# A change to a kernel

A Trainium2 kernel in Tile. Each change is traced through the code before it is run; then its result is given, and at the end why.

## The inputs

From the reference program:

~~~python
D_MODEL = 1024
BATCH = 1
SEQ = 512
DEPTH = 2
DEC_BATCH = 8
DEC_SEQ = 8
PAST_LEN = 2048
PAGE_SIZE = 128
N_A = DEPTH // 2
N_B = DEPTH - N_A
CONV_K = 31
FFN_CONV_K = 3
D_FF = 2816
N_HEADS = 16
N_KV_HEADS = 4
HEAD_DIM = 64
GROUP = N_HEADS // N_KV_HEADS
WINDOW = 128
N_BUCKETS = 32
MAX_DISTANCE = 128
PLE_DIM = 256
EPS = 1e-6
SCALE = HEAD_DIM ** -0.5
NEG = -1e30
kernel_name = "yoco_conformer_swa_sink_decoder_step"
_drawn_inputs = setup_inputs
def setup_inputs(seed: int = 0) -> dict:
    key = jax.random.key(seed)
    ks = iter(jax.random.split(key, 48))
    def nrm(shape, scale):
        return jax.random.normal(next(ks), shape, jnp.float32) * scale
    def gain(shape):
        return 1.0 + nrm(shape, 0.05)
    D, F = D_MODEL, D_FF
    QD = N_HEADS * HEAD_DIM
    KD = N_KV_HEADS * HEAD_DIM
    WB = min(WINDOW, PAST_LEN)
    return {
        'x_prompt': nrm((BATCH, SEQ, D), 1.0),
        'x_sample': nrm((DEC_BATCH, DEC_SEQ, D), 1.0),
        'state_conv': nrm((N_A, DEC_BATCH, CONV_K - 1, D), 0.5),
        'state_ffn': nrm((DEPTH, DEC_BATCH, FFN_CONV_K - 1, 2 * F), 0.5),
        'cache_k': nrm((DEC_BATCH, WB, N_KV_HEADS, HEAD_DIM), 1.0),
        'cache_v': nrm((DEC_BATCH, WB, N_KV_HEADS, HEAD_DIM), 1.0),
        'p_prompt': nrm((DEPTH, BATCH, SEQ, PLE_DIM), 1.0),
        'p_sample': nrm((DEPTH, DEC_BATCH, DEC_SEQ, PLE_DIM), 1.0),
        'g_mix': gain((DEPTH, D)),
        'cm_w_pw1': nrm((N_A, D, 2 * D), D ** -0.5),
        'cm_b_pw1': nrm((N_A, 2 * D), 0.02),
        'cm_w_dw': nrm((N_A, CONV_K, D), CONV_K ** -0.5),
        'cm_b_dw': nrm((N_A, D), 0.02),
        'cm_ln_g': gain((N_A, D)),
        'cm_ln_b': nrm((N_A, D), 0.02),
        'cm_w_pw2': nrm((N_A, D, D), 0.5 * D ** -0.5),
        'cm_b_pw2': nrm((N_A, D), 0.02),
        'at_w_q': nrm((N_B, D, QD), D ** -0.5),
        'at_g_q': gain((N_B, HEAD_DIM)),
        'at_sinks': nrm((N_B, N_HEADS), 1.0),
        'at_w_o': nrm((N_B, QD, D), 0.5 * QD ** -0.5),
        'kv_g': gain((D,)),
        'kv_w_k': nrm((D, KD), D ** -0.5),
        'kv_w_v': nrm((D, KD), D ** -0.5),
        'kv_g_k': gain((HEAD_DIM,)),
        'rel_bias': nrm((N_BUCKETS, N_HEADS), 0.5),
        'g_ffn': gain((DEPTH, D)),
        'ffn_w_up': nrm((DEPTH, D, 2 * F), D ** -0.5),
        'ffn_w_dw': nrm((DEPTH, FFN_CONV_K, 2 * F), FFN_CONV_K ** -0.5),
        'ffn_b_dw': nrm((DEPTH, 2 * F), 0.02),
        'ffn_w_down': nrm((DEPTH, F, D), 0.5 * F ** -0.5),
        'g_ple': gain((DEPTH, D)),
        'ple_w_gate': nrm((DEPTH, D, D), D ** -0.5),
        'ple_w_proj': nrm((DEPTH, PLE_DIM, D), 0.5 * PLE_DIM ** -0.5),
    }
def setup_inputs(seed=0):
    import zlib
    import numpy as np
    out = dict(_drawn_inputs(seed))
    spreads = {}
    factors = {'cm_b_pw1': 2.672,
     'cm_b_dw': 4.489,
     'cm_ln_g': 3.011,
     'cm_ln_b': 8.0,
     'at_g_q': 8.0,
     'at_sinks': 24.988,
     'ffn_b_dw': 5.267,
     'g_ple': 23.325,
     'cm_b_pw2': 3.182}
    for name, (base, spread) in spreads.items():
        noise = np.random.default_rng([zlib.crc32(name.encode()), seed]).standard_normal(out[name].shape)
        drawn = base * np.exp(spread * noise) if base else spread * noise
        out[name] = __import__('jax').numpy.asarray(drawn.astype(out[name].dtype))
    for name, factor in factors.items():
        out[name] = (out[name] * factor).astype(out[name].dtype)
    return out
~~~

## The kernel

This version passes the check below. Parts that the changes do not touch are left out, as marked.

~~~python
from contextlib import ExitStack
import numpy as np
import concourse.bass as bass
import concourse.tile as tile
from concourse import mybir
from concourse.masks import make_identity
from concourse._compat import with_exitstack
F32 = mybir.dt.float32
F32R = mybir.dt.float32r
I32 = mybir.dt.int32
AF = mybir.ActivationFunctionType
ALU = mybir.AluOpType
PSUM = bass.MemoryType.PSUM
DRAM = bass.MemoryType.DRAM
P = 128
D = 1024
KD = D // P
F = 2816
NPAIR = F // P
SEQ, NB, NT = 512, 8, 8
CK = 31
CPE = (0, 0, 31, 0, 0, 31, 8, 8)
DGB = 7
PEAT = {4: 2, 7: 5}
UB = 5
EPS = 1e-6
SCALE = 64 ** -0.5
NEG = -1e30
MAGIC = 1597463007.0
PARTS = (0, 1)
PN = (256, 320)
PTB = ((0, 128), (0, 128, 192))
GROUPS = ((0, 1, 2, 3), (4, 5, 6, 7), (8, 9, 10, 11), (12, 13, 14, 15), (16, 17, 18, 19), (20, 21))
def part_cols(part):
    return [(0, 0, 128), (128, 128, 128)] + ([(256, 192, 64)] if part else [])
def ffn_order():
    seq, pend = [], []
    for p in range(NPAIR + 1):
        if p < NPAIR:
            seq.append(("A", p))
        ready = list(pend)
        if ready:
            seq.append(("DA", ready[0]))
        if p >= 1:
            seq.append(("B", p - 1))
            if ready:
                seq.append(("DB", ready[0]))
                pend.remove(ready[0])
            for gi, g in enumerate(GROUPS):
                if g[-1] == p - 1:
                    pend.append(gi)
    for g in pend:
        seq += [("DA", g), ("DB", g)]
    return seq
def chunk_list():
    L = []
    def cols(key, ph, name, l, c0):
        L.append((key, ph, (8, P), lambda a: a[name][l][:, c0:c0 + P].reshape(8, P, P).transpose(1, 0, 2)))
    def four(key, ph, name, l, c0):
        for hf in range(2):
            L.append((key + (hf,), ph, (4, 256), lambda a, hf=hf: (a[name] if l is None else a[name][l])[hf * 512:(hf + 1) * 512, c0:c0 + 256].reshape(4, P, 256).transpose(1, 0, 2)))
    def row(key, ph, name, l, k):
        L.append((key, ph, (1, D), lambda a: a[name][l][k * P:(k + 1) * P, None, :]))
    def ffn(l):
        for kind, i in ffn_order():
            if kind == "A":
                cols(("up", l, i, 0), "ffn", "ffn_w_up", l, i * P)
                cols(("up", l, i, 1), "ffn", "ffn_w_up", l, F + i * P)
            elif kind == "DA":
                for k in GROUPS[i]:
                    row(("dn", l, k), "ffn", "ffn_w_down", l, k)
        for c in range(4):
            four(("pg", l, c), "ffn", "ple_w_gate", l, c * 256)
# ... lines 74 to 90 left out
def column_list():
    v = lambda x: np.asarray(x).reshape(-1, P)
    twice = lambda x: np.tile(np.asarray(x).reshape(1, 64), (1, 2))
    L = []
    for n, key, i in (("g_mix0", "g_mix", 0), ("g_mix1", "g_mix", 1), ("kv_g", "kv_g", None), ("g_ffn0", "g_ffn", 0),
                      ("g_ffn1", "g_ffn", 1), ("g_ple0", "g_ple", 0), ("g_ple1", "g_ple", 1), ("ln_g", "cm_ln_g", 0),
                      ("ln_b", "cm_ln_b", 0), ("b_dw", "cm_b_dw", 0), ("b_pw2", "cm_b_pw2", 0)):
        L.append((n, 8, lambda a, key=key, i=i: v(a[key] if i is None else a[key][i])))
    L.append(("b_pw1", 16, lambda a: v(a["cm_b_pw1"])))
    L.append(("cw", 248, lambda a: v(a["cm_w_dw"])))
    L.append(("fw", 264, lambda a: v(a["ffn_w_dw"])))
    L.append(("fb", 88, lambda a: v(a["ffn_b_dw"])))
    L.append(("gq", 1, lambda a: twice(a["at_g_q"])))
    L.append(("gk", 1, lambda a: twice(a["kv_g_k"])))
    L.append(("sink", 16, lambda a: np.broadcast_to(a["at_sinks"].reshape(16, 1), (16, P))))
    L.append(("sinkc", 1, lambda a: np.repeat(a["at_sinks"].reshape(1, 16), 8, axis=1)))
    return L
NCOL = sum(n for _, n, _ in column_list())
class Trunk:
    def __init__(self, ctx, tc, a, o):
        self.ctx, self.tc, self.nc, self.a, self.o = ctx, tc, tc.nc, a, o
    def hi(self, out, in_):
        self.nc.scalar.copy(out=out, in_=in_)
    def lo(self, out, in_, hi):
        self.nc.vector.tensor_tensor(out=out, in0=in_, in1=hi.bitcast(F32), op=ALU.subtract)
    def bank(self, name="ps", st=False):
        if st:
            return self.stp.tile([P, 512], F32, tag="st", name=name)
        return self.mmp.tile([P, 512], F32, tag="mm", name=name)
    def mm3(self, out, wh, wl, xh, xl, start, stop):
        mm = self.nc.tensor.matmul
        mm(out, lhsT=wh, rhs=xh, start=start, stop=False)
        mm(out, lhsT=wh, rhs=xl, start=False, stop=False)
        mm(out, lhsT=wl, rhs=xh, start=False, stop=stop)
    def tr(self, out, in_):
        k = in_.shape[0]
        self.nc.tensor.transpose(out=out, in_=in_, identity=self.ident[:k, :k])
    def plan(self):
        self.chunks, self.index = chunk_list(), {}
        for i, c in enumerate(self.chunks):
            self.index[c[0]] = i
        self.loaded = {}
        self.next = 0
        self.live = [0, 0]
        self.cur_phase = None
    def ensure(self, upto, need=-1):
        nc = self.nc
        while self.next < len(self.chunks) and self.next <= upto:
            key, ph, shape, _ = self.chunks[self.next]
            if self.live[0] < self.wn:
                which = 0
            elif ph == self.cur_phase and self.live[1] < self.w2n[ph]:
                which = 1
            else:
# ... lines 145 to 147 left out
            raw = self.rawp.tile([P, 1024], F32, tag="raw", name="raw")
            nc.sync.dma_start(out=raw, in_=self.a["w"][self.next])
            pool = self.w2p if which else self.wp
            h = pool.tile([P, 1024], F32R, tag="wh", name="wh")
            l = pool.tile([P, 1024], F32R, tag="wl", name="wl")
# ... lines 153 to 158 left out
    def w(self, key):
        i = self.index[key]
        self.ensure(i + self.look, i)
        return self.loaded[key][:2]
    def done(self, *keys):
        for key in keys:
            self.live[self.loaded.pop(key)[2]] -= 1
    def phase(self, name, pool=None):
        self.cur_phase = name
        if self.w2n[name]:
            self.w2p = pool
    def rsqrt(self, ps, nb, mul, key):
        nc, sp = self.nc, self.smp
        v = sp.tile([P, nb], F32, tag="rs_v", name="rs_v")
        y = sp.tile([P, nb], F32, tag="rs_y", name="rs_y")
        t = sp.tile([P, nb], F32, tag="rs_t", name="rs_t")
# ... lines 175 to 183 left out
    def bcast_tok(self, y, part):
        nc = self.nc
        n = PN[part]
        dg = self.nmp.tile([P, 320], F32, tag="dg", name="dg")
        for b, (c0, t0, w) in enumerate(part_cols(part)):
            nc.vector.tensor_scalar(out=dg[:, c0:c0 + w], in0=self.ident[:, P - w:], scalar1=y[:, b:b + 1], scalar2=None, op0=ALU.mult)
        R = self.bank("R", st=True)
        nc.tensor.matmul(R[:, :n], lhsT=self.ones, rhs=dg[:, :n], start=True, stop=True)
        return R
    def colsum(self, tiles, part):
        nc = self.nc
        c = self.bank("col", st=True)
        for b, t0 in enumerate(PTB[part]):
            for i, t in enumerate(tiles):
                mm = nc.tensor.matmul(c[:, b:b + 1], lhsT=t[:, t0:t0 + P], rhs=self.ones[:, 0:1], start=i == 0, stop=i == len(tiles) - 1)
                if b + i == 0:
                    self.tc.keep_in_program_order(mm)
        return c
    def sq_acc(self, part, m):
        nc, n = self.nc, PN[part]
        if m == 0:
            self.ss[part] = self.nmp.tile([P, 320], F32, tag=f"ss{part}", name="ss", bufs=1)
            nc.scalar.activation(out=self.ss[part][:, :n], in_=self.h[part][:, 0], func=AF.Square)
            return
        t = self.nmp.tile([P, 320], F32, tag="sq", name="sq")
        nc.scalar.activation(out=t[:, :n], in_=self.h[part][:, m], func=AF.Square)
        nc.vector.tensor_tensor(out=self.ss[part][:, :n], in0=self.ss[part][:, :n], in1=t[:, :n], op=ALU.add)
    def norm_r(self, part):
        c = self.colsum([self.ss[part]], part)
        nb = len(PTB[part])
        y = self.rsqrt(c[:, :nb], nb, 1.0 / D, "n")
        return self.bcast_tok(y, part)
    def norm_apply(self, part, R, g):
        nc, n = self.nc, PN[part]
        hh, hl = self.hn[part]
        for k in range(KD):
            t = self.nmp.tile([P, 320], F32, tag="nt", name="nt")
            nc.vector.scalar_tensor_tensor(out=t[:, :n], in0=self.h[part][:, k], scalar=g[:, k:k + 1], in1=R[:, :n], op0=ALU.mult, op1=ALU.mult)
            self.hi(hh[:, k, 2:2 + n], t[:, :n])
            self.lo(hl[:, k, 2:2 + n], t[:, :n], hh[:, k, 2:2 + n])
    def norm(self, part, g):
        self.norm_apply(part, self.norm_r(part), g)
    def scaled(self, part, m, g):
        nc, n = self.nc, PN[part]
        hh, hl = (x[:, m, 2:2 + n] for x in self.hn[part])
        nc.scalar.mul(out=hh, in_=self.h[part][:, m], mul=g[:, m:m + 1])
        nc.vector.scalar_tensor_tensor(out=hl, in0=self.h[part][:, m], scalar=g[:, m:m + 1], in1=hh.bitcast(F32), op0=ALU.mult, op1=ALU.subtract)
    def rms_rows(self, part, c, pool, tag):
        nc, n = self.nc, PN[part]
        nb = len(PTB[part])
        R = self.bcast_tok(self.rsqrt(c[:, :nb], nb, 1.0 / D, "n"), part)
        r = pool.tile([P, n], F32, tag=f"{tag}{part}", name=tag, bufs=1)
        nc.scalar.copy(out=r, in_=R[:, :n])
        return r
    def sq_col(self, c, part, src, m):
        nc, n = self.nc, PN[part]
        t = self.nmp.tile([P, 320], F32, tag="sq", name="sq")
        nc.scalar.activation(out=t[:, :n], in_=src, func=AF.Square)
        if m == 0:
            nc.tensor.matmul(c[:, :len(PTB[part])], lhsT=self.ones, rhs=self.zero[:, :len(PTB[part])], start=True, stop=False)
        for b, t0 in enumerate(PTB[part]):
            nc.tensor.matmul(c[:, b:b + 1], lhsT=t[:, t0:t0 + P], rhs=self.ones[:, 0:1], start=False, stop=m == KD - 1 and b == len(PTB[part]) - 1)
    def hn_tail(self):
        for i in range(2):
            self.nc.gpsimd.tensor_copy(out=self.hn[1][i][:, :, 0:2], in_=self.hn[0][i][:, :, 256:258].bitcast(F32))
    def lin(self, out, wblk, part, c0=2, n=None, xs=None):
        n = PN[part] if n is None else n
        xh, xl = self.hn[part] if xs is None else xs
        K = len(wblk)
        for k, (wh, wl) in enumerate(wblk):
            self.mm3(out, wh, wl, xh[:, k, c0:c0 + n], xl[:, k, c0:c0 + n], k == 0, k == K - 1)
    def wcols(self, key):
        h, l = self.w(key)
        return [(h[:, k], l[:, k]) for k in range(8)]
    def wfour(self, key, mi):
        r = []
        for hf in range(2):
            h, l = self.w(key + (hf,))
            r += [(h[:, k, mi * P:(mi + 1) * P], l[:, k, mi * P:(mi + 1) * P]) for k in range(4)]
        return r
    def setup(self):
        nc, tc, ctx, a = self.nc, self.tc, self.ctx, self.a
        E = ctx.enter_context
        cp = E(tc.tile_pool(name="cp", bufs=1))
        self.cp = cp
        self.rawp = E(tc.tile_pool(name="rawp", bufs=3))
        self.wn = 4
        self.wp = E(tc.tile_pool(name="wp", bufs=self.wn))
        self.smp = E(tc.tile_pool(name="smp", bufs=2))
        self.nmp = E(tc.tile_pool(name="nmp", bufs=2))
        self.mmp = E(tc.tile_pool(name="mmp", bufs=6, space=PSUM))
        self.stp = E(tc.tile_pool(name="stp", bufs=2, space=PSUM))
        self.drp = E(tc.tile_pool(name="drp", bufs=1, space=DRAM))
        self.w2n = {"conv": 2, "ffn": 4, "att": 0}
        self.look = 4
        self.plan()
        self.ss = [None, None]
        self.ident = cp.tile([P, P], F32, name="ident")
        make_identity(nc, self.ident)
        self.ones = cp.tile([P, P], F32, name="ones")
        nc.vector.memset(self.ones, 1.0)
        self.mean = cp.tile([P, P], F32, name="mean")
        nc.vector.memset(self.mean, 1.0 / D)
        self.zero = cp.tile([P, 4], F32, name="zero")
        nc.vector.memset(self.zero, 0.0)
        self.half = cp.tile([P, 2], F32, name="half")
        nc.vector.memset(self.half, 0.0)
        nc.vector.memset(self.half[0:64, 0:1], 1.0)
        nc.vector.memset(self.half[64:128, 1:2], 1.0)
        self.h = [cp.tile([P, KD, PN[p]], F32, name=f"h{p}") for p in PARTS]
        self.hn = [[cp.tile([P, KD, 2 + PN[p]], F32R, name=f"hn{p}{i}") for i in range(2)] for p in PARTS]
        for i in range(2):
            nc.vector.memset(self.hn[0][i][:, :, 0:2].bitcast(F32), 0.0)
    def columns(self):
        nc, a = self.nc, self.a
        t = self.cp.tile([P, NCOL], F32, name="cols")
        nc.sync.dma_start(out=t, in_=a["cols"])
        self.col = {}
        r = 0
        for n, w, _ in column_list():
            self.col[n] = t[:, r:r + w]
            r += w
        self.gqs = self.cp.tile([P, 1], F32, name="gqs")
        nc.vector.tensor_scalar(out=self.gqs, in0=self.col["gq"], scalar1=SCALE, scalar2=None, op0=ALU.mult)
        self.gk, self.sink, self.sinkc = self.col["gk"], self.col["sink"], self.col["sinkc"]
    def fw_col(self, l, k, blk):
        c = (l * 3 + k) * 44 + blk
        return self.col["fw"][:, c:c + 1]
    def fb_col(self, l, blk):
        c = l * 44 + blk
        return self.col["fb"][:, c:c + 1]
    def load_x(self, part, m):
        self.nc.sync.dma_start(out=self.h[part][:, m:m + 4], in_=self.a[f"x{part}"][:, m:m + 4])
    def norm_x(self, part, sp):
        if part == 0:
            c = self.bank("xcol", st=True)
            for m in range(KD):
                self.scaled(part, m, self.col["g_mix0"])
                self.sq_col(c, part, self.h[part][:, m], m)
            self.Rx = self.rms_rows(part, c, sp, "Rx")
        else:
            for m in range(KD):
                self.sq_acc(part, m)
            self.norm(part, self.col["g_mix0"])
    def bias_table(self, sp):
        nc, a = self.nc, self.a
        tab = sp.tile([32, 16], F32, tag="tab", name="tab", bufs=1)
        nc.gpsimd.dma_start(out=tab, in_=a["rel_bias"])
        oh = sp.tile([32, 384], F32, tag="pst", name="oh")
        nc.gpsimd.dma_start(out=oh, in_=a["c_onehot"])
        ng = sp.tile([16, 384], F32, tag="pst", name="ng")
        nc.gpsimd.dma_start(out=ng, in_=a["c_neg"])
        ps = self.bank("bps", st=True)
        nc.tensor.matmul(ps[0:16, :384], lhsT=tab, rhs=oh, start=True, stop=True)
        nc.vector.tensor_tensor(out=ng, in0=ps[0:16, :384], in1=ng, op=ALU.add)
        self.d_bias = self.drp.tile([16, P, 383], F32, name="d_bias")
        nc.gpsimd.dma_start(out=self.d_bias, in_=ng[:, 0:383].unsqueeze(1).to_broadcast([16, P, 383]))
    def bias_rows(self, out, h0, nh, nq, ns):
        d = self.d_bias
        st = [[P * 383, nh], [382, nq]]
        if out.shape[0] == P and len(out.shape) == 3:
            st = st[::-1]
        self.nc.sync.dma_start(out=out, in_=bass.AP(tensor=d.tensor, offset=d.offset + h0 * P * 383 + 127, ap=st + [[1, ns]]))
    def proj(self, l, part, sp):
        nc, n = self.nc, PN[part]
        raw = sp.tile([P, 2, 320], F32, tag="praw", name="praw", bufs=1)
        self.tc.keep_in_program_order(nc.sync.dma_start(out=raw[:, :, :n], in_=self.a[f"p{part}"][l]))
        pT = [sp.tile([P, 2, n], F32R, tag=f"pT{i}", name="pT", bufs=1) for i in range(2)]
        self.hi(pT[0], raw[:, :, :n])
        self.lo(pT[1], raw[:, :, :n], pT[0])
        for m in range(KD):
            ps = self.bank("proj")
            wb = []
            for k in range(2):
                wh, wl = self.w(("proj", l, k))
                wb.append((wh[:, 0, m * P:(m + 1) * P], wl[:, 0, m * P:(m + 1) * P]))
            self.lin(ps[:, :n], wb, part, c0=0, xs=pT)
            if m % 2 == 0:
                st = sp.tile([P, 2, n], F32, tag="pst", name="pst")
            nc.scalar.copy(out=st[:, m % 2], in_=ps[:, :n])
            if m % 2:
                nc.sync.dma_start(out=self.d_pp[(l, part)][:, m - 1:m + 1], in_=st)
        if part:
            self.done(("proj", l, 0), ("proj", l, 1))
    def conv_stage(self):
        nc, tc, a, o = self.nc, self.tc, self.a, self.o
        self.columns()
        self.ensure(0)
        self.load_x(0, 0)
        self.load_x(0, 4)
        self.ensure(3)
        self.load_x(1, 0)
        self.load_x(1, 4)
        self.d_pp = {(l, p): self.drp.tile([P, KD, PN[p]], F32, name=f"d_pp{l}{p}") for l in range(2) for p in PARTS}
        with tc.tile_pool(name="w2c", bufs=2) as w2, tc.tile_pool(name="cvp", bufs=2) as sp:
            self.phase("conv", w2)
            self.norm_x(0, sp)
            cc = sp.tile([P, KD, 576], F32, tag="cc", name="cc", bufs=1)
            cwh = sp.tile([P, 248], F32R, tag="cwh", name="cwh", bufs=1)
            cwl = sp.tile([P, 248], F32R, tag="cwl", name="cwl", bufs=1)
            self.hi(cwh, self.col["cw"])
            self.lo(cwl, self.col["cw"], cwh)
            ucat = sp.tile([P, KD, 94], F32, tag="ucat", name="ucat", bufs=1)
            us, uhs, cps = {}, {}, {}
            def wcol(t, k, m):
                return t[:, k * 8 + m:k * 8 + m + 1]
            def smp(t, c0, n):
                return t[:, 542:].rearrange("p (b r) -> p b r", b=8)[:, :, c0:c0 + n]
            def pw1(m, part):
                n = PN[part]
                if part == 0:
                    u = sp.tile([P, 846], F32, tag="u", name="u", bufs=UB)
                    us[m] = u
                    if CPE[m]:
                        uhs[m] = [sp.tile([P, 542], F32R, tag=f"uh{i}", name="uh") for i in range(2)]
                    nc.gpsimd.memset(u[:, 0:30], 0.0)
                    tc.keep_in_program_order(nc.sync.dma_start(out=u[:, 542:], in_=a["sc"][m]))
                u = us[m]
                wa, wg = self.wcols(("pw1", m, 0)), self.wcols(("pw1", m, 1))
                pg = self.bank("pg")
                self.lin(pg[:, :n], wg, part)
                pa = self.bank("pa")
                self.lin(pa[:, :n], wa, part)
                sg = sp.tile([P, 320], F32, tag="sg", name="sg")
                if part == 0:
                    nc.vector.tensor_tensor(out=sg[:, :n], in0=pg[:, :n], in1=self.Rx, op=ALU.mult)
                    ua = sp.tile([P, 256], F32, tag="ua", name="ua")
                    nc.vector.tensor_tensor(out=ua, in0=pa[:, :n], in1=self.Rx, op=ALU.mult)
                else:
                    ua = pa
                nc.scalar.activation(out=sg[:, :n], in_=sg[:, :n] if part == 0 else pg[:, :n], func=AF.Sigmoid, bias=self.col["b_pw1"][:, 8 + m:9 + m], scale=1.0)
                ba = self.col["b_pw1"][:, m:m + 1]
                o0 = 30 + part * 256
                nc.vector.scalar_tensor_tensor(out=u[:, o0:o0 + 256], in0=ua[:, 0:256], scalar=ba, in1=sg[:, 0:256], op0=ALU.add, op1=ALU.mult)
                if CPE[m]:
                    h0, h1 = (0, 286) if part == 0 else (286, 542)
                    uh, ul = uhs[m]
                    self.hi(uh[:, h0:h1], u[:, h0:h1])
                    self.lo(ul[:, h0:h1], u[:, h0:h1], uh[:, h0:h1])
                if part:
                    self.done(("pw1", m, 0), ("pw1", m, 1))
                    nc.vector.scalar_tensor_tensor(out=smp(u, 30, 8), in0=ua[:, 256:320].rearrange("p (b t) -> p b t", b=8), scalar=ba, in1=sg[:, 256:320].rearrange("p (b t) -> p b t", b=8), op0=ALU.add, op1=ALU.mult)
                    nc.gpsimd.tensor_copy(out=ucat[:, m, 0:30], in_=u[:, 512:542])
                    nc.gpsimd.tensor_copy(out=ucat[:, m, 30:94].rearrange("p (b t) -> p b t", b=8), in_=smp(u, 30, 8))
                    if m == KD - 1:
                        nc.gpsimd.dma_start(out=o["conv_new"], in_=ucat)
            def taps_pe(m):
                ps = self.bank("cps")
                uh, ul = uhs[m]
                for k in range(CPE[m]):
                    dg = sp.tile([P, 2, P], F32R, tag="dg", name="dg", bufs=DGB)
                    d = nc.scalar.mul(out=dg[:, 0], in_=self.ident, mul=wcol(cwh, k, m).bitcast(F32))
                    tc.keep_in_program_order(d)
                    nc.scalar.mul(out=dg[:, 1], in_=self.ident, mul=wcol(cwl, k, m).bitcast(F32))
                    self.mm3(ps, dg[:, 0], dg[:, 1], uh[:, k:k + 512], ul[:, k:k + 512], k == 0, k == CPE[m] - 1)
                if CPE[m] == CK:
                    nc.scalar.activation(out=cc[:, m, 0:512], in_=ps, func=AF.Identity, scale=1.0, bias=self.col["b_dw"][:, m:m + 1])
                else:
                    cps[m] = ps
            def taps_dve(m, c0, n):
                c = cc[:, m, c0:c0 + n]
                for k in range(CPE[m], CK):
                    x = us[m][:, c0 + k:c0 + k + n]
                    w = wcol(self.col["cw"], k, m)
                    if k == CPE[m]:
                        nc.vector.tensor_scalar(out=c, in0=x, scalar1=w, scalar2=self.col["b_dw"][:, m:m + 1], op0=ALU.mult, op1=ALU.add)
                    else:
                        nc.vector.scalar_tensor_tensor(out=c, in0=x, scalar=w, in1=c, op0=ALU.mult, op1=ALU.add)
                if CPE[m]:
                    nc.vector.tensor_tensor(out=c, in0=cps[m][:, c0:c0 + n], in1=c, op=ALU.add)
            def after(x, y):
                tc.add_manual_dep(x.ins, y.ins.name, mybir.DependencyInfo(mybir.DependencyClass.NoSync, mybir.DependencyReason.DATA), reason="issue_after")
            def taps_smp(m):
                u = us[m]
                for i, (k0, k1) in enumerate(((0, 16), (16, CK))):
                    pr = sp.tile([P, 16, 8, 8], F32, tag="pr", name="pr", bufs=1)
                    for k in range(k0, k1):
                        d = nc.scalar.mul(out=pr[:, k - k0], in_=smp(u, k, 8), mul=wcol(self.col["cw"], k, m))
                        if k == 0:
                            first = tc.keep_in_program_order(d)
                        else:
                            after(d, first)
                    c = cc[:, m, 512:576] if i == 0 else sp.tile([P, 64], F32, tag="pc", name="pc")
                    nc.vector.tensor_reduce(out=c, in_=pr[:, 0:k1 - k0].rearrange("p k b t -> p (b t) k"), axis=mybir.AxisListType.X, op=ALU.add)
                nc.vector.scalar_tensor_tensor(out=cc[:, m, 512:576], in0=c, scalar=self.col["b_dw"][:, m:m + 1], in1=cc[:, m, 512:576], op0=ALU.add, op1=ALU.add)
            def part_c(part):
                return [cc[:, m, part * 256:part * 256 + PN[part]] for m in range(KD)]
            for m in range(KD + 1):
                if m in PEAT:
                    taps_pe(PEAT[m])
                if m < KD:
                    pw1(m, 0)
                    if m == 0:
                        self.norm_x(1, sp)
                        taps_dve(0, 0, 256)
                    if m == 4:
                        self.bias_table(sp)
                        tc.keep_in_program_order(nc.gpsimd.dma_start(out=o["conv_old"], in_=a["state_conv"][0][:, 8:30, :]))
                if m:
                    pw1(m - 1, 1)
                    taps_smp(m - 1)
                    if m == 1:
                        taps_dve(0, 256, 256)
                    elif m < KD - 1 and CPE[m - 1] < CK:
                        taps_dve(m - 1, 0, 512)
            for part in PARTS:
                for m in range(KD - 2, KD):
                    if part == 0 and CPE[m]:
                        taps_pe(m)
                    if CPE[m] < CK:
                        taps_dve(m, part * 256, 256)
                self.layernorm(part_c(part), part)
                if part == 0:
                    for l in range(2):
                        for q in PARTS:
                            self.proj(l, q, sp)
            for c, part in ((0, 0), (1, 0), (0, 1), (1, 1), (2, 0), (3, 0), (2, 1), (3, 1)):
                self.pw2(c, part)
                if part == 0 and c == 3:
                    self.norm(0, self.col["g_ffn0"])
            self.norm(1, self.col["g_ffn0"])
            self.hn_tail()
    def layernorm(self, cc, part):
        nc, n = self.nc, PN[part]
        nb = len(PTB[part])
        hh, hl = self.hn[part]
        R = self.bank("mu", st=True)
        for m in range(KD):
            nc.tensor.matmul(R[:, :n], lhsT=self.mean, rhs=cc[m], start=m == 0, stop=m == KD - 1)
        c2 = self.bank("var", st=True)
        for m in range(KD):
            nc.vector.tensor_tensor(out=cc[m], in0=cc[m], in1=R[:, :n], op=ALU.subtract)
            self.sq_col(c2, part, cc[m], m)
        y = self.rsqrt(c2[:, :nb], nb, 1.0 / D, "ln")
        R = self.bcast_tok(y, part)
        for m in range(KD):
            t = self.nmp.tile([P, 320], F32, tag="nt", name="lnt")
            nc.vector.tensor_tensor(out=t[:, :n], in0=cc[m], in1=R[:, :n], op=ALU.mult)
            nc.scalar.activation(out=t[:, :n], in_=t[:, :n], func=AF.Silu, scale=self.col["ln_g"][:, m:m + 1], bias=self.col["ln_b"][:, m:m + 1])
            self.hi(hh[:, m, 2:2 + n], t[:, :n])
            self.lo(hl[:, m, 2:2 + n], t[:, :n], hh[:, m, 2:2 + n])
    def pw2(self, c, part):
        nc, n = self.nc, PN[part]
        for mi in range(2):
            m = 2 * c + mi
            ps = self.bank("p2")
            self.lin(ps[:, :n], self.wfour(("pw2", c), mi), part)
            nc.vector.scalar_tensor_tensor(out=self.h[part][:, m], in0=ps[:, :n], scalar=self.col["b_pw2"][:, m:m + 1], in1=self.h[part][:, m], op0=ALU.add, op1=ALU.add)
            self.sq_acc(part, m)
        if part:
            self.done(("pw2", c, 0), ("pw2", c, 1))
    def up(self, l, p, part):
        nc, sp = self.nc, self.fp
        n = PN[part]
        cs = []
        for g in range(2):
            blk = g * NPAIR + p
            ps = self.bank("up")
            self.lin(ps[:, :n + 2], self.wcols(("up", l, p, g)), part, c0=0, n=n + 2)
            w0, w1, w2 = (self.fw_col(l, k, blk) for k in range(3))
            b = self.fb_col(l, blk)
            c = sp.tile([P, 336], F32, tag=f"c{g}", name=f"c{g}")
            if part == 0:
                src, m = ps, 256
            else:
                src, m = sp.tile([P, 338], F32, tag="ue", name="ue"), 336
# ... lines 550 to 552 left out
                nc.scalar.copy(out=sv[:, :, 2:10], in_=ps[:, 258:322].rearrange("p (b t) -> p b t", b=8))
                tail = src[:, 256:336]
                tail = bass.AP(tensor=tail.tensor, offset=tail.offset, ap=[tail.ap[0], [10, 9], [1, 2]])
                nc.gpsimd.tensor_copy(out=self.stash[:, :, :, blk], in_=tail)
            nc.scalar.activation(out=c[:, :m], in_=src[:, 0:m], func=AF.Identity, scale=w0, bias=b)
            nc.vector.scalar_tensor_tensor(out=c[:, :m], in0=src[:, 1:m + 1], scalar=w1, in1=c[:, :m], op0=ALU.mult, op1=ALU.add)
            nc.vector.scalar_tensor_tensor(out=c[:, :m], in0=src[:, 2:m + 2], scalar=w2, in1=c[:, :m], op0=ALU.mult, op1=ALU.add)
            if g == 0:
                nc.scalar.activation(out=c[:, :m], in_=c[:, :m], func=AF.Silu)
            cs.append(c)
            if part:
                self.done(("up", l, p, g))
        f = sp.tile([P, 320], F32, tag="f", name="f")
# ... lines 566 to 569 left out
        fh = sp.tile([P, 1, n], F32R, tag=f"fh{part}", name="fh", bufs=6 - part)
        fl = sp.tile([P, 1, n], F32R, tag=f"fl{part}", name="fl", bufs=6 - part)
# ... lines 572 to 574 left out
    def down(self, l, gi, part):
        nc, n = self.nc, PN[part]
        g = GROUPS[gi]
        last = gi == len(GROUPS) - 1
        for m in range(KD):
            ps = self.bank("dn")
            for i, k in enumerate(g):
                wh, wl = self.w(("dn", l, k))
                fh, fl = self.ft[(part, k)]
                self.mm3(ps[:, :n], wh[:, 0, m * P:(m + 1) * P], wl[:, 0, m * P:(m + 1) * P], fh[:, 0], fl[:, 0], i == 0, i == len(g) - 1)
            nc.vector.tensor_tensor(out=self.h[part][:, m], in0=ps[:, :n], in1=self.h[part][:, m], op=ALU.add)
            if last:
                self.sq_acc(part, m)
                self.scaled(part, m, self.col[f"g_ple{l}"])
        if part:
            self.done(*[("dn", l, k) for k in g])
    def ple(self, l, c, part, hook):
        nc, n = self.nc, PN[part]
        for mi in range(2):
            m = 2 * c + mi
            if mi == 0:
                pp = self.fp.tile([P, 2, 320], F32, tag="pp", name="pp", bufs=3)
                nc.sync.dma_start(out=pp[:, :, :n], in_=self.d_pp[(l, part)][:, m:m + 2])
            pg = self.bank("plg")
            self.lin(pg[:, :n], self.wfour(("pg", l, c), mi), part)
            s = self.fp.tile([P, 320], F32, tag="f", name="sgm")
# ... lines 601 to 607 left out
    def y_out(self, part, m):
        if m % 2:
            self.nc.sync.dma_start(out=self.o[f"y{part}"][:, m - 1:m + 1], in_=self.h[part][:, m - 1:m + 1])
    def ffn_stage(self, l):
        nc, tc = self.nc, self.tc
        with tc.tile_pool(name=f"w2f{l}", bufs=4) as w2, tc.tile_pool(name=f"fp{l}", bufs=2) as fp:
# ... lines 614 to 616 left out
            self.sf = fp.tile([P, 704], F32, tag="sf", name="sf", bufs=1)
            self.stash = fp.tile([P, 9, 2, 44], F32, tag="stash", name="stash", bufs=1)
            nc.sync.dma_start(out=self.sf, in_=self.a["sf"][l])
            for i, (kind, x) in enumerate(ffn_order()):
                if kind == "A":
                    self.up(l, x, 0)
                elif kind == "B":
                    self.up(l, x, 1)
                else:
                    part = 0 if kind == "DA" else 1
                    self.down(l, x, part)
                    if x == len(GROUPS) - 1:
                        self.Rp[part] = self.rms_rows(part, self.colsum([self.ss[part]], part), fp, "Rp")
            nc.gpsimd.dma_start(out=self.o["ffn_new"][l], in_=self.stash)
            hook = self.sq_acc if l == 0 else self.y_out
            for c in range(5):
                if c < 4:
                    self.ple(l, c, 0, hook)
                if c:
                    self.ple(l, c - 1, 1, hook)
                if c == 3 and l == 0:
                    self.RA = self.norm_r(0)
                    self.norm_apply(0, self.RA, self.col["kv_g"])
# ... lines 640 to 642 left out
    def head_r(self, src, part, sq_pool):
        nc, n = self.nc, PN[part]
        nb = len(PTB[part])
        J = len(src)
        col = self.bank("hcol", st=True)
        for j, s in enumerate(src):
            t = self.nmp.tile([P, 320], F32, tag="sq", name="hsq")
            nc.scalar.activation(out=t[:, :n], in_=s, func=AF.Square)
            for b, t0 in enumerate(PTB[part]):
                c = b * 2 * J + 2 * j
                nc.tensor.matmul(col[:, c:c + 2], lhsT=t[:, t0:t0 + P], rhs=self.half, start=True, stop=True)
        y = self.rsqrt(col[:, :nb * 2 * J], nb * 2 * J, 1.0 / 64, "h")
        Rs = []
        for j in range(J):
            R = self.bank("hR", st=True)
            ye = sq_pool.tile([P, 3, 2, 64], F32, tag="ye", name="ye")
# ... lines 659 to 661 left out
            for b in reversed(range(nb)):
                t0 = PTB[part][b]
                self.tr(R[:, t0:t0 + P], ye[:, b].rearrange("p h d -> p (h d)"))
            Rs.append(R)
        return Rs
    def kv_part(self, part):
# ... lines 668 to 670 left out
        for m in range(2):
            ps = self.bank("kps")
            self.lin(ps[:, :n], self.wfour(("wk",), m), part)
            kps.append(ps)
        Rs = self.head_r([p[:, :n] for p in kps], part, ap)
        for m in range(2):
            kn = ap.tile([P, 320], F32, tag="kn", name="kn")
# ... lines 678 to 692 left out
        for b, t0 in enumerate(PTB[part]):
            ps = self.bank("vps")
            for k in range(KD):
                wh, wl = self.w(("wv", k // 4))
                xs = [x[:, k, 2 + t0:2 + t0 + P] for x in (hh, hl)]
# ... lines 698 to 700 left out
                mm(ps[:, :256], lhsT=xs[0], rhs=ws[1], start=False, stop=False)
                mm(ps[:, :256], lhsT=xs[1], rhs=ws[0], start=False, stop=k == KD - 1)
            if b < 2:
                blk = part * 2 + b
                self.hi(self.vt[0][:, blk], ps[:, :256])
                self.lo(self.vt[1][:, blk], ps[:, :256], self.vt[0][:, blk])
                if blk == 3:
                    v = ap.tile([P, 256], F32, tag="kt", name="vo", bufs=1)
# ... lines 709 to 715 left out
    def q_part(self, kv, part):
        nc, n, ap = self.nc, PN[part], self.ap
        qps = []
        for mi in range(2):
            ps = self.bank("qps")
            self.lin(ps[:, :n], self.wfour(("wq", kv), mi), part)
            qps.append(ps)
        if part:
            self.done(("wq", kv, 0), ("wq", kv, 1))
        Rs = self.head_r([p[:, :n] for p in qps], part, ap)
        qs = ap.tile([P, 4, 256], F32R, tag="qs", name="qs", bufs=6)
        self.qs[(part, kv)] = qs
        for mi in range(2):
            qn = ap.tile([P, 320], F32, tag="kn", name="qn")
# ... lines 730 to 743 left out
    def attend1(self, kv, part, j):
# ... lines 745 to 748 left out
        W = 256 if nb else 128
        k0 = (nb - 1) * P if nb else 0
        s0 = 256 - W
        L = ap.tile([P, 4, 256], F32, tag="L", name="L")
        mx = self.smp.tile([P, 4], F32, tag="mx", name="mx")
        sm = self.smp.tile([P, 4], F32, tag="sm", name="sm")
        for g2 in range(2):
            S = self.bank("S")
            Sv = S.rearrange("p (g s) -> p g s", g=2)
            for i in range(2):
                g = 2 * g2 + i
                lq = qs[:, g, j * P:(j + 1) * P]
                nc.tensor.matmul(Sv[:, i, :W], lhsT=lq, rhs=hh[:, kv, k0:k0 + W], start=True, stop=False)
                nc.tensor.matmul(Sv[:, i, :W], lhsT=lq, rhs=ll[:, kv, k0:k0 + W], start=False, stop=True)
            for i in range(2):
                g = 2 * g2 + i
# ... lines 765 to 774 left out
    def attend2(self, kv, part, j):
        nc, ap = self.nc, self.ap
        nb = part * 2 + j
        L = self.Ls.pop((kv, part, j))
        nk = 2 if nb else 1
        O = self.bank("O")
        for kb in range(nk):
            T = self.bank("T", st=True)
            for g in range(4):
                self.tr(T[:, g * P:(g + 1) * P], L[:, g, kb * P:(kb + 1) * P])
            ph = ap.tile([P, 512], F32R, tag="ph", name="ph")
            pl = ap.tile([P, 512], F32R, tag="pl", name="pl")
# ... lines 787 to 797 left out
        oh, ol = self.hn[part]
        c0 = 2 + j * P
        for par in range(2):
            d = (slice(par * 64, par * 64 + 64), slice(2 * kv, 2 * kv + 2), slice(c0, c0 + P))
            self.hi(oh[d], ov[:, :, par])
            self.lo(ol[d], ov[:, :, par], oh[d])
    def softmax_stats(self, mx, sk, n):
        nc = self.nc
        es = self.smp.tile([P, n], F32, tag="es", name="es")
        nc.vector.tensor_tensor(out=mx, in0=mx, in1=sk, op=ALU.max)
        nc.vector.tensor_scalar(out=mx, in0=mx, scalar1=-1.0, scalar2=None, op0=ALU.mult)
        nc.vector.tensor_tensor(out=es, in0=mx, in1=sk, op=ALU.add)
        nc.scalar.activation(out=es, in_=es, func=AF.Exp)
        return es
    def sample_scores(self):
        nc, ap, a = self.nc, self.ap, self.a
        Ls = ap.tile([P, 8, 136], F32, tag="Ls", name="Ls", bufs=1)
        mx = self.smp.tile([P, 8], F32, tag="smx", name="smx")
        sm = self.smp.tile([P, 8], F32, tag="ssm", name="ssm")
        for b in range(8):
            kt = ap.tile([P, 2, 136], F32, tag="kct", name="kctt")
            nc.sync.dma_start(out=kt, in_=a["ck"][b])
            nc.gpsimd.tensor_copy(out=kt[:, :, 128:136], in_=self.ksn[:, :, b * 8:(b + 1) * 8])
            sp = self.bank("ssc", st=True)
            for pr in range(2):
                nc.tensor.matmul(sp[pr * 64:pr * 64 + 64, :136], lhsT=self.qbd[:, pr, b], rhs=kt[:, pr], start=True, stop=True)
            nc.vector.tensor_tensor_reduce(out=Ls[:, b], in0=sp[:, :136], in1=self.biass, scale=1.0, scalar=-3.0e38, op0=ALU.add, op1=ALU.max, accum_out=mx[:, b:b + 1])
        skb = self.sinkc.to_broadcast([P, 8])
# ... lines 826 to 833 left out
    def sample_values(self):
        nc, ap, a = self.nc, self.ap, self.a
        Ls = self.Lsm
        pn = ap.tile([P, 64], F32, tag="pn", name="pn", bufs=1)
        nc.vector.tensor_copy(out=pn.rearrange("p (b s) -> p b s", b=8), in_=Ls[:, :, 128:136])
        tn = self.bank("tn", st=True)
        self.tr(tn[0:64, 0:128], pn)
        pbd = ap.tile([64, 2, 8, 64], F32, tag="qs", name="pbd", bufs=6)
# ... lines 842 to 845 left out
        O = [self.bank("SO0"), self.bank("SO1")]
        for pr in range(2):
            nc.tensor.matmul(O[pr], lhsT=self.vsn[:, pr * P:(pr + 1) * P], rhs=pbd[:, pr].rearrange("p b r -> p (b r)"), start=True, stop=False)
        for b in range(8):
            vc = ap.tile([P, 256], F32, tag="kc", name="vc")
            nc.sync.dma_start(out=vc, in_=a["cv"][b])
            ps = self.bank("ptb", st=True)
            self.tr(ps[:, 0:P], Ls[:, b, 0:128])
            pt = ap.tile([P, P], F32, tag="ptb", name="ptbs")
# ... lines 855 to 857 left out
        os_ = ap.tile([P, 8, 64], F32, tag="ph", name="os")
# ... lines 859 to 869 left out
    def wo(self, c, part):
        nc, n = self.nc, PN[part]
        for mi in range(2):
            m = 2 * c + mi
            ps = self.bank("wo")
            self.lin(ps[:, :n], self.wfour(("wo", c), mi), part)
            nc.vector.tensor_tensor(out=self.h[part][:, m], in0=ps[:, :n], in1=self.h[part][:, m], op=ALU.add)
            self.sq_acc(part, m)
        if part:
            self.done(("wo", c, 0), ("wo", c, 1))
    def att_stage(self):
        nc, tc, a, o = self.nc, self.tc, self.a, self.o
        with tc.tile_pool(name="ap", bufs=2) as ap:
            self.ap = ap
            self.phase("att")
            one = lambda s, n, dt=F32: ap.tile(s, dt, tag=n, name=n, bufs=1)
# ... lines 886 to 903 left out
            def bias(kv):
                self.bias = ap.tile([P, 4, 256], F32, tag="bias", name="bias")
                self.bias_rows(self.bias, 4 * kv, 4, P, 256)
# ... lines 907 to 928 left out
            for c, part in ((0, 1), (2, 0), (1, 1), (3, 0), (2, 1), (3, 1)):
                self.wo(c, part)
                if part == 0 and c == 3:
                    self.norm(0, self.col["g_ffn1"])
            self.norm(1, self.col["g_ffn1"])
            self.hn_tail()
    def run(self):
        self.setup()
        self.conv_stage()
        self.hn_tail_done = True
        self.ffn_stage(0)
        self.att_stage()
        self.ffn_stage(1)
@with_exitstack
def trunk_kernel(ctx, tc, a, o):
    Trunk(ctx, tc, a, o).run()
_OUTS = [('y0', (P, KD, PN[0])), ('y1', (P, KD, PN[1])), ('conv_old', (8, 22, D)), ('conv_new', (P, KD, 94)),
# ... lines 946 to 961 left out
def _pack(a):
# ... lines 963 to 965 left out
    w = chunk_list()
    r["w"] = np.empty((len(w), P, 1024), np.float32)
    for i, c in enumerate(w):
        r["w"][i] = c[3](a).reshape(P, 1024)
# ... lines 970 to 972 left out
    for l in range(2):
        for i, x in enumerate(parts(a["p_prompt"][l, 0], a["p_sample"][l].reshape(64, 256))):
            r.setdefault(f"p{i}", np.empty((2, P, 2, PN[i]), np.float32))[l] = feat(x)
    sc = np.zeros((KD, P, 8, 38), np.float32)
    sc[:, :, :, :30] = a["state_conv"][0].reshape(8, 30, KD, P).transpose(2, 3, 0, 1)
    r["sc"] = sc.reshape(KD, P, 304)
    r["sf"] = a["state_ffn"].reshape(2, 8, 2, 44, P).transpose(0, 4, 1, 2, 3).reshape(2, P, 704)
    ck = np.zeros((8, P, 2, 136), np.float32)
# ... lines 981 to 1001 left out
def kernel(**inputs):
# ... lines 1003 to 1006 left out
    for name, x in _pack({k: np.asarray(v) for k, v in inputs.items()}).items():
        arrays[f"in_{name}_dram"] = x
        a[name] = nc.dram_tensor(f"in_{name}_dram", x.shape, mybir.dt.from_np(x.dtype), kind="ExternalInput").ap()
    for name, shape in _OUTS:
        o[name] = nc.dram_tensor(f"out_{name}_dram", shape, F32, kind="ExternalOutput").ap()
    with tile.TileContext(nc, schedule_with_timeline_sim=True) as tc:
        trunk_kernel(tc, a, o)
    r = run_bass_kernel_spmd(nc, [arrays], core_ids=[0])
    return _unpack({n: r.results[0][f"out_{n}_dram"] for n, _ in _OUTS})
~~~

## The check

Each version is built for the chip and then run in the instruction-level simulator with its race detector on. The run must end, and the outputs must be finite and agree with the reference within bounds. A version can fail by a data race, a semaphore race, a deadlock, NaN or inf, wrong values, a read of memory that it has not written, or a refusal by the build. The simulator fills memory that was never written with NaN and refuses most reads of bytes that still belong to an earlier tile. Tile gives a tile its slot at its first write; tiles of one tag take their slots in the order in which the code first writes them, while other ready work may be reordered; a deadlock over slots is found when the kernel is built.

## Change 1, to the kernel above

~~~diff
--- before.py
+++ after.py
@@ -19,9 +19,11 @@
 NPAIR = F // P
 SEQ, NB, NT = 512, 8, 8
 CK = 31
-CPE = (0, 0, 31, 0, 0, 31, 8, 8)
+CPE = (0, 0, 31, 0, 0, 0, 31, 31)
+PEAT = {6: 2}
 DGB = 7
-PEAT = {4: 2, 7: 5}
+LAG = 2
+SPLIT = 5
 UB = 5
 EPS = 1e-6
 SCALE = 64 ** -0.5
@@ -316,11 +318,10 @@
         self.nc.sync.dma_start(out=self.h[part][:, m:m + 4], in_=self.a[f"x{part}"][:, m:m + 4])
     def norm_x(self, part, sp):
         if part == 0:
-            c = self.bank("xcol", st=True)
             for m in range(KD):
                 self.scaled(part, m, self.col["g_mix0"])
-                self.sq_col(c, part, self.h[part][:, m], m)
-            self.Rx = self.rms_rows(part, c, sp, "Rx")
+                self.sq_acc(part, m)
+            self.Rx = self.rms_rows(part, self.colsum([self.ss[part]], part), sp, "Rx")
         else:
             for m in range(KD):
                 self.sq_acc(part, m)
@@ -384,7 +385,7 @@
             self.hi(cwh, self.col["cw"])
             self.lo(cwl, self.col["cw"], cwh)
             ucat = sp.tile([P, KD, 94], F32, tag="ucat", name="ucat", bufs=1)
-            us, uhs, cps = {}, {}, {}
+            us, uhs, cps, tail = {}, {}, {}, []
             def wcol(t, k, m):
                 return t[:, k * 8 + m:k * 8 + m + 1]
             def smp(t, c0, n):
@@ -450,7 +451,12 @@
                     else:
                         nc.vector.scalar_tensor_tensor(out=c, in0=x, scalar=w, in1=c, op0=ALU.mult, op1=ALU.add)
                 if CPE[m]:
+                    tail.append((m, c0, n))
+            def taps_add():
+                for m, c0, n in tail:
+                    c = cc[:, m, c0:c0 + n]
                     nc.vector.tensor_tensor(out=c, in0=cps[m][:, c0:c0 + n], in1=c, op=ALU.add)
+                tail.clear()
             def after(x, y):
                 tc.add_manual_dep(x.ins, y.ins.name, mybir.DependencyInfo(mybir.DependencyClass.NoSync, mybir.DependencyReason.DATA), reason="issue_after")
             def taps_smp(m):
@@ -468,6 +474,7 @@
                 nc.vector.scalar_tensor_tensor(out=cc[:, m, 512:576], in0=c, scalar=self.col["b_dw"][:, m:m + 1], in1=cc[:, m, 512:576], op0=ALU.add, op1=ALU.add)
             def part_c(part):
                 return [cc[:, m, part * 256:part * 256 + PN[part]] for m in range(KD)]
+            pend = []
             for m in range(KD + 1):
                 if m in PEAT:
                     taps_pe(PEAT[m])
@@ -483,15 +490,21 @@
                     pw1(m - 1, 1)
                     taps_smp(m - 1)
                     if m == 1:
-                        taps_dve(0, 256, 256)
-                    elif m < KD - 1 and CPE[m - 1] < CK:
-                        taps_dve(m - 1, 0, 512)
+                        pend.append((0, 256, 256))
+                    elif m - 1 < SPLIT and CPE[m - 1] < CK:
+                        pend.append((m - 1, 0, 512))
+                    if len(pend) > LAG:
+                        taps_dve(*pend.pop(0))
+            for x in pend:
+                taps_dve(*x)
+            for m in range(KD):
+                if CPE[m] and m not in PEAT.values():
+                    taps_pe(m)
             for part in PARTS:
-                for m in range(KD - 2, KD):
-                    if part == 0 and CPE[m]:
-                        taps_pe(m)
+                for m in range(SPLIT, KD):
                     if CPE[m] < CK:
                         taps_dve(m, part * 256, 256)
+                taps_add()
                 self.layernorm(part_c(part), part)
                 if part == 0:
                     for l in range(2):
~~~

### Trace

1. The hunks in order.
 - `CPE` becomes (0, 0, 31, 0, 0, 0, 31, 31) and `PEAT` becomes {6: 2}. `LAG = 2` and `SPLIT = 5` are new. These touch tags `uh0`, `uh1`, `dg`, `mm` and tile `cc`.
 - `norm_x(0)` drops its `xcol` bank and `sq_col`. It now uses `sq_acc` (tag `ss0`, one buffer, and tag `sq`) and `colsum` (tag `st`).
 - `tail` is a new list. `taps_dve` appends to it, and the new `taps_add` performs the add from `cps`.
 - `pend` delays `taps_dve`, which lengthens the lives of tag `u` (UB=5).
 - After the loop, `pend` is drained and `taps_pe` runs for blocks not in `PEAT`. The part loop starts at `SPLIT`.

2. Who writes the squares in the new `norm_x(0)`? At m=0, `sq_acc` sets `self.ss[0]` and writes `[:, :256]` by Square of `h[0][:, 0]`. For m=1 to 7 it writes a `sq` tile `[:, :256]` and adds it in. `colsum` reads `t[:, 0:128]` and `t[:, 128:256]`, since `PTB[0]` is (0, 128), so all 256 columns read are written. `self.ss` is set to [None, None] in `setup`, before `conv_stage`, and m=0 replaces it.

3. PSUM in that path: `c[:, 0:1]` and `c[:, 1:2]` share one bank. Each is a single matmul with start and stop both true, because there is one tile in the list. The Trainium skill's PSUM page says that a first matmul clears the bits of the bank but not its data, so the second group leaves column 0 intact. `rsqrt` reads `c[:, :2]`, and both columns are written. `bcast_tok` then takes a second `st` bank while `col` can still be held. The tag has two buffers, so this fits, and `col` is freed by its last reader, which is earlier code.

4. Does `keep_in_program_order` on the first `colsum` matmul make a cycle? In `norm_x(0)` it precedes every `pw1` matmul in the code. It waits on `ss0`, which depends only on `h[0]`, and that is loaded by `load_x(0, 0)` and `load_x(0, 4)` earlier. No later instruction is needed by it. The tile `ss0` is taken again in `pw2(0, 0)`, after `colsum` has read the first one, so the single buffer is not wanted twice at once.

5. Is the value the same? `hn[0]` is still h times g by `scaled`, and `Rx` is still the reciprocal root of the mean square, multiplied in after `pw1`. The sum over 1024 features is now added in eight F32 terms and then across partitions, the same form that `norm_r` uses. Finite and equal to rounding.

6. Does `u` run out of slots? Run the loop.
 - m=0: u0 is written; `taps_dve(0, 0, 256)`.
 - m=1: u1; `pend` is [(0,256,256)].
 - m=2: u2; `pend` gains (1,0,512), length 2, no pop.
 - m=3: u3; block 2 has CPE 31, nothing appended, length 2.
 - m=4: u4; (3,0,512) makes length 3, so (0,256,256) is emitted.
 - m=5: `pw1(5, 0)` writes u5, which needs a freed slot. The last read of u0 was emitted at m=4, so the release is earlier in the code. Then (4,0,512) makes length 3 and (1,0,512) is emitted.
 - m=6: u6 needs a second freed slot; the last read of u1 was at m=5.
 - m=7: u7 needs a third freed slot. Readers of u2 are the hi and lo copies, `taps_smp(2)` and the `ucat` copies, all by m=3.
 Each of these readers stands before the writer that needs the slot.

7. Could the kept DMA into `u[:, 542:]` close a cycle at m=5? If u5 takes u0's slot, it waits for `taps_dve(0, 256, 256)`, which needs u0 up to column 542, written by `pw1(0, 1)` at m=1. That needs only weights of block 0 and `hn[1]`. No weight requested after the DMA is involved, so nothing loops back.

8. After the loop `pend` is [(3,0,512), (4,0,512)], and u3 and u4 are still owned because these reads are still to come: u5, u6, u7 took the slots of u0, u1, u2. u5 is read by `taps_dve(5, 0, 256)` and later `taps_dve(5, 256, 256)`. It keeps its slot until that last read, and no new `u` tile follows.

9. `uh` has two buffers per tag. Tiles are made for blocks 2, 6 and 7. uh2 and uh6 take the two slots. uh7 needs the slot of uh2, whose last reader is `taps_pe(2)`, emitted at the start of m=6, before `pw1(7, 0)` at m=7. uh6 and uh7 then stay live until `taps_pe(6)` and `taps_pe(7)`. Both halves, 0 to 286 and 286 to 542, are written by m=8. Taps read k to k+512, at most 30+512=542, inside the tile.

10. `taps_pe` with 31 taps: `dg` has seven buffers, so tap 7 waits for the matmuls of tap 0, earlier in the code. For all three blocks `CPE[m] == CK`, so the activation evacuates `ps` into `cc[:, m, 0:512]` at once and the `mm` bank is freed. No bank is held across the layernorm now.

11. Does `taps_add` read a missing `cps[m]`? `tail` is appended only when `CPE[m]` is nonzero inside `taps_dve`, and `taps_dve` is called only for CPE below 31. Those blocks are 0, 1, 3, 4 and 5, all with CPE 0. So `tail` stays empty and the loop does nothing. `cps` is never read.

12. Is every column of `cc` written before `layernorm`? Columns 0 to 512: block 0 in two halves, 1 by pop, 2 by `taps_pe` at m=6, 3 and 4 in the drain, 5 by halves in the part loop, 6 and 7 by the new `taps_pe` loop (`PEAT.values()` holds only 2). Columns 512 to 576 come from `taps_smp(0..7)`. `layernorm` on part 0 rewrites 0 to 256 in place, and part 1's `taps_dve(5, 256, 256)` writes 256 to 512, then part 1 reads 256 to 576. No column is counted twice or skipped.

13. Remaining places: the order of `self.w` requests is unchanged, so the slots of weights behave as before; the middle of `ensure` is left out, but its call sequence does not move. `zero` is still used by `sq_col` in `layernorm`. No tag is new or wider, so space does not grow. Names `pend`, `tail`, `LAG` and `SPLIT` are all defined before use.

14. Weighing: no fault was found. The riskiest new access is the delayed read of u0 against the `u` slots, emitted by `if len(pend) > LAG` firing at m=4, one trip before `pw1(5, 0)`. Second is uh7 against uh2, closed by `PEAT = {6: 2}` standing before m=7. The forecast is that the version will pass, with a small doubt left for how the scheduler orders work over the exactly filled `u` slots.

Verdict before the run: it passes the check (chance of passing: 88 in 100).

### Result

The version passed the check.

## Why change 1 passed

A near version deadlocked:

~~~text
DeadlockException: Deadlock detected!
Tile uh_1352 (needed by I-1424, InstTensorCopy from kernel.py::114) is waiting for a slot of tag 'uh0' of pool 'cvp' (bufs=2); all of that tag's slots are held by uh_1151, uh_940.
Tile wh_2610 (needed by I-2612, InstTensorCopy from kernel.py::114) is waiting for a slot of tag 'wh' (without tag= or offset=, a tile's tag is its name) of pool 'w2c' (bufs=2); all of that tag's slots are held by wh_1528, wh_1534.
Tile raw_2921 (needed by I-2922, InstDMACopy from kernel.py::150) is waiting for a slot of tag 'raw' (without tag= or offset=, a tile's tag is its name) of pool 'rawp' (bufs=3); all of that tag's slots are held by raw_2608, raw_2614, raw_2915.
[cut]
~~~

From that version to this one:

~~~diff
--- before.py
+++ after.py
@@ -20,7 +20,8 @@
 SEQ, NB, NT = 512, 8, 8
 CK = 31
-CPE = (0, 0, 0, 0, 8, 8, 31, 31)
+CPE = (0, 0, 31, 0, 0, 0, 31, 31)
+PEAT = {6: 2}
 DGB = 7
-LAG = 1
+LAG = 2
 SPLIT = 5
 UB = 5
@@ -476,4 +477,6 @@
             pend = []
             for m in range(KD + 1):
+                if m in PEAT:
+                    taps_pe(PEAT[m])
                 if m < KD:
                     pw1(m, 0)
@@ -495,6 +498,6 @@
             for x in pend:
                 taps_dve(*x)
-            for m in range(KD - 1, -1, -1):
-                if CPE[m]:
+            for m in range(KD):
+                if CPE[m] and m not in PEAT.values():
                     taps_pe(m)
             for part in PARTS:
~~~

Each `uhs[m]` takes one slot of `uh0` and of `uh1`, and these tags have two slots (`name="uh"`, pool default `bufs=2`). Its last reader is `taps_pe(m)`. The deciding rule, from the check's description and the message, is that a tag's tiles are first written in code order, so a third tile needs an earlier one whose readers do not depend on later writes.

Here blocks 2, 6 and 7 make `uh` tiles. `PEAT = {6: 2}` with `taps_pe(PEAT[m])` runs block 2's taps at the start of trip 6. `pw1(6, 0)` takes the second slot, and `pw1(7, 0)` takes uh2's. Blocks 6 and 7 keep their slots until the loop after the trips, which skips `PEAT.values()`, so block 2 gains no late reader.

The near version gave blocks 4, 5, 6 and 7 nonzero `CPE`, and every `taps_pe` stood after the loop. The message shows `uh_1352` waiting for `uh0`, held by `uh_1151` and `uh_940`: likely block 6 waiting on blocks 5 and 4, whose readers come only after block 7. The waits on `wh_2610` and `raw_2921` likely follow from that stall.

In the kernel before change 1, blocks 2, 5, 6 and 7 were protected by `PEAT = {4: 2, 7: 5}`.

The trace in hindsight. The forecast was right. Step 9 decided it: three `uh` tiles, two slots, and uh2's last reader before `pw1(7, 0)`. Step 14 ranked that second, behind the `u` slots, whereas the near version's message names `uh0`; the step 9 account itself holds. Step 13 rested on the partly unseen `ensure` and steps 3 and 5 on the partly unseen `rsqrt`. The pass settles step 14's doubt over scheduling with all five `u` slots in use, for the build and the simulator only; a chip run is not run.

To carry over. When a change picks which blocks keep tiles of a small tag for later readers, count the tiles made before the first reader that releases one, and check that this reader stands before the write that needs its slot.
